# A change to a kernel

A Trainium2 kernel in raw Bass. Each change is traced through the code before it is run; then its result is given, and at the end why.

## The inputs

From the reference program:

~~~python
D_MODEL = 1024
BATCH = 1
SEQ = 1024
DEPTH = 1
DEC_BATCH = 8
DEC_SEQ = 4
PAST_LEN = 8192
PAGE_SIZE = 128
PLE_DIM = 256
GDN_WIDTH = D_MODEL // 2
GDN_HEAD_DIM = 128
GDN_HEADS = GDN_WIDTH // GDN_HEAD_DIM
GDN_QKV_DIM = 3 * GDN_WIDTH
GDN_CONV = 4
GDN_CHUNK = 64
SC_WIDTH = D_MODEL - GDN_WIDTH
SC_CONV = 3
D_FF = 4 * D_MODEL
EPS = 1e-6
OFF_QKV = 0
OFF_A = OFF_QKV + GDN_QKV_DIM
OFF_B = OFF_A + GDN_HEADS
OFF_Z = OFF_B + GDN_HEADS
OFF_SC_B = OFF_Z + GDN_WIDTH
OFF_SC_C = OFF_SC_B + SC_WIDTH
OFF_SC_H = OFF_SC_C + SC_WIDTH
IN_DIM = OFF_SC_H + SC_WIDTH
kernel_name = "hymba_gdn_shortconv_decode_step"
_drawn_inputs = setup_inputs
def setup_inputs(seed: int = 0) -> dict:
    key = jax.random.key(seed)
    ks = jax.random.split(key, 24)
    f32 = jnp.float32
    nrm = lambda k_, shape, scale: jax.random.normal(k_, shape, f32) * scale
    gain = lambda k_, shape: 1.0 + 0.02 * jax.random.normal(k_, shape, f32)
    a_init = jax.random.uniform(ks[10], (DEPTH, GDN_HEADS), f32, 1.0, 16.0)
    dt = jnp.exp(jax.random.uniform(ks[11], (DEPTH, GDN_HEADS), f32, np.log(1e-3), np.log(1e-1)))
    return {
        "x_prompt": nrm(ks[0], (BATCH, SEQ, D_MODEL), 1.0),
        "x_sample": nrm(ks[1], (DEC_BATCH, DEC_SEQ, D_MODEL), 1.0),
        "state_gdn_conv": nrm(ks[2], (DEPTH, DEC_BATCH, GDN_CONV - 1, GDN_QKV_DIM), 1.0),
        "state_gdn": nrm(ks[3], (DEPTH, DEC_BATCH, GDN_HEADS, GDN_HEAD_DIM, GDN_HEAD_DIM), 0.3),
        "state_sc_conv": nrm(ks[4], (DEPTH, DEC_BATCH, SC_CONV - 1, SC_WIDTH), 1.0),
        "p_prompt": nrm(ks[5], (DEPTH, BATCH, SEQ, PLE_DIM), 1.0),
        "p_sample": nrm(ks[6], (DEPTH, DEC_BATCH, DEC_SEQ, PLE_DIM), 1.0),
        "norm_mix": gain(ks[7], (DEPTH, D_MODEL)),
        "w_in": nrm(ks[8], (DEPTH, D_MODEL, IN_DIM), D_MODEL ** -0.5),
        "w_conv_qkv": nrm(ks[9], (DEPTH, GDN_CONV, GDN_QKV_DIM), GDN_CONV ** -0.5),
        "a_log": jnp.log(a_init),
        "dt_bias": dt + jnp.log(-jnp.expm1(-dt)),
        "w_gdn_norm": gain(ks[12], (DEPTH, GDN_HEAD_DIM)),
        "w_conv_sc": nrm(ks[13], (DEPTH, SC_CONV, SC_WIDTH), SC_CONV ** -0.5),
        "w_out": nrm(ks[14], (DEPTH, D_MODEL, D_MODEL), D_MODEL ** -0.5),
        "norm_mlp": gain(ks[15], (DEPTH, D_MODEL)),
        "w_up": nrm(ks[16], (DEPTH, D_MODEL, D_FF), D_MODEL ** -0.5),
        "w_down": nrm(ks[17], (DEPTH, D_FF, D_MODEL), D_FF ** -0.5),
        "norm_ple": gain(ks[18], (DEPTH, D_MODEL)),
        "w_ple_gate": nrm(ks[19], (DEPTH, D_MODEL, D_MODEL), D_MODEL ** -0.5),
        "w_ple_proj": nrm(ks[20], (DEPTH, PLE_DIM, D_MODEL), PLE_DIM ** -0.5),
        "norm_f": gain(ks[21], (D_MODEL,)),
    }
def setup_inputs(seed=0):
    import zlib
    import numpy as np
    out = dict(_drawn_inputs(seed))
    spreads = {}
    factors = {'w_gdn_norm': 8.0, 'norm_mlp': 3.749, 'norm_ple': 8.0, 'norm_f': 2.747}
    for name, (base, spread) in spreads.items():
        noise = np.random.default_rng([zlib.crc32(name.encode()), seed]).standard_normal(out[name].shape)
        drawn = base * np.exp(spread * noise) if base else spread * noise
        out[name] = jnp.asarray(drawn.astype(out[name].dtype))
    for name, factor in factors.items():
        out[name] = (out[name] * factor).astype(out[name].dtype)
    return out
~~~

## The kernel

This version passes the check below. Parts that the changes do not touch are left out, as marked.

~~~python
import concourse.bass as bass
from concourse import mybir
from contextlib import ExitStack
P = 128
D = 1024
KD = D // P
TP = 1024
NB = 8
NT = 4
TS = NB * NT
T = TP + TS
TH = T // 3
NTT = TP // P
H = 4
GW = H * P
QKV = 3 * GW
NQ = QKV // P
SCW = D - GW
NSC = SCW // P
CW = 4
SW = 3
PAD = CW - 1
SEG = PAD + NT
PRE = PAD + TP + NB * SEG
CV = PRE - PAD
FF = 4 * D
FC = 4
NFC = FF // P // FC
PLE = 256
KP = PLE // P
EPS = 1e-6
OFF_A = QKV
OFF_Z = OFF_A + 2 * H
OFF_SB = OFF_Z + GW
OFF_SC = OFF_SB + SCW
OFF_SH = OFF_SC + SCW
QSCALE = float(P) ** -0.5
LEVELS = 7
NPAR = NTT + 1
STEPS = (["begin0", "prep_norm0", "prep_kk0", "prep_norm1", "prep_kk1", "prep_x0", "prep_x1"]
         + [f"{w}{x}_{l}" for l in range(1, LEVELS) for w, x in (("y", 0), ("y", 1), ("z", 0), ("z", 1))]
         + [f"{s}{x}" for x in range(2) for s in ("s_in", "s_solve", "s_out", "s_norm")])
BODY_MM = 4 * KD * 9
FILL = {"begin0": 50, "prep_norm0": 38, "prep_norm1": 38, "prep_kk0": 16, "prep_kk1": 18, "prep_x0": 4, "prep_x1": 2,
# ... lines 45 to 49 left out
def fill_range(step):
    at = sum(FILL[s] for s in STEPS[:STEPS.index(step)])
    return at, at + FILL[step]
def thirds_after(step):
    a, b = fill_range(step)
    return [t for t in range(12) if a < 24 * (t + 1) <= b]
# ... lines 56 to 81 left out
        self.evacuated = sem("evacuated")
# ... lines 83 to 159 left out
        self.sq_made = sem("sq_made")
        self.ssq_added = sem("ssq_added")
# ... lines 162 to 173 left out
        self.p_lo_made = sem("p_lo_made")
        self.gate_made = sem("gate_made")
        self.x_scaled = sem("x_scaled")
        self.rt_mm = sem("rt_mm")
        self.rt_root = sem("rt_root")
        self.rt_ready = sem("rt_ready")
        self.y_turned = sem("y_turned")
        self.y_act = sem("y_act")
        self.y_dve = sem("y_dve")
def trunk(nc, x_p, x_s, st_qkv, st_gdn, st_sc, p_p, p_s, norm_mix, w_in, w_cq, a_log, dt_bias, w_gn, w_cs,
# ... lines 184 to 186 left out
    ALU, ACT = mybir.AluOpType, mybir.ActivationFunctionType
    MUL, ADD, SUB, MAX, MIN = ALU.mult, ALU.add, ALU.subtract, ALU.max, ALU.min
    ds = bass.ds
    z_dram = nc.dram_tensor("z_spill", (H, P, T), f32, kind="Internal").ap()
    y_dram = nc.dram_tensor("ysc_spill", (NSC * P, T), f32, kind="Internal").ap()
# ... lines 192 to 198 left out
    with ctx:
        def sb(name, shape, dt=f32, scope=ctx):
            return scope.enter_context(nc.sbuf_tensor(name, shape, dt))
        def sem(name):
            return ctx.enter_context(nc.semaphore(name))
# ... lines 204 to 208 left out
        ident = sb("ident", [P, P])
        ones = sb("ones", [P, P])
# ... lines 211 to 214 left out
        n_fin = sb("n_fin", [P, KD])
        eps = sb("eps", [P, 1])
        gnw = sb("gnw", [P, 1])
        r_tok = sb("r_tok", [P, NPAR])
# ... lines 219 to 250 left out
        S = sb("S", [P, H, P], scope=mixer)
        Tb = [sb(f"Tb{i}", [P, H, P], scope=mixer) for i in range(5)]
        kn = [sb(f"kn{x}", [P, H, P], scope=mixer) for x in range(2)]
        AT = [sb(f"AT{x}", [P, H, P], scope=mixer) for x in range(2)]
        PT = [sb(f"PT{x}", [P, H, P], scope=mixer) for x in range(2)]
        qg = [sb(f"qg{x}", [P, H, P], scope=mixer) for x in range(2)]
        X = [sb(f"X{x}", [P, H, P], scope=mixer) for x in range(2)]
        XT = [sb(f"XT{x}", [P, H, P], scope=mixer) for x in range(2)]
# ... lines 259 to 268 left out
        xres = sb("xres", [P, KD, T], scope=tail)
        ssq = sb("ssq", [P, T], scope=tail)
        tm = [sb(f"tm{i}", [P, TH], scope=tail) for i in range(2)]
        sq = [sb(f"sq{i}", [P, TH], scope=tail) for i in range(2)]
# ... lines 273 to 278 left out
        p_hi = sb("p_hi", [P, KP, T], f32r, scope=ple)
        p_lo = sb("p_lo", [P, KP, T], f32r, scope=ple)
        p_tok = [sb(f"p_tok{t}", [P, PLE], scope=ple) for t in range(NTT + 1)]
        gate = sb("gate", [P, H, T], scope=ple)
        y_tok = [sb(f"y_tok{i}", [P, D], scope=ple) for i in range(3)]
        ple.close()
        pg = [ctx.enter_context(nc.psum_tensor(f"pg{i}", [P, 512], f32)) for i in range(3)]
        bk = [ctx.enter_context(nc.psum_tensor(f"bk{i}", [P, 512], f32)) for i in range(5)]
# ... lines 287 to 289 left out
        y_sent = [sem(f"y_sent{i}") for i in range(3)]
        sm = Signals(sem)
        def at(base, p=0, step=1):
            return base if isinstance(p, int) and p == 0 else p * step + base
        def twelfths(b, p, q):
            return at(12 * b + q, p, 24)
        def cols(n):
            return slice(n * TH, (n + 1) * TH)
        def tokens(t):
            return P if t < NTT else TS
        def heads(ap):
            return ap.rearrange("p (h t) -> p h t", h=H)
        def spread(ap, n):
            return ap[:, :, None].to_broadcast([ap.shape[0], ap.shape[1], n])
        def samples(ap):
            return ap[:, PAD + TP:PRE].rearrange("p (b s) -> p b s", s=SEG)
        def sample_cv(ap):
            return samples(ap)[:, :, 0:NT]
        def flat(ap):
            return ap[:, :, :].rearrange("p h t -> p (h t)")
        SMALL = H * TS
        def hsmall(ap):
            return ap.rearrange("p (h t) -> p h t", h=H)
        U_QKV, U_B, U_OUT = 1, 1 + NQ, 1 + NQ + 16
        U_MLP = U_OUT + KD
        U_PLE = U_MLP + 8 * NFC
        N_UNITS = U_PLE + 10
        def up_unit(c):
            return U_MLP if c == 0 else U_MLP + 4 + 8 * (c - 1)
        def down_unit(c):
            return U_MLP + 8 * (c + 1) if c < NFC - 1 else U_MLP + 8 * NFC - 4
        MLP_ORDER = [("up", 0)]
        for _c in range(NFC):
            if _c + 1 < NFC:
                MLP_ORDER.append(("up", _c + 1))
            MLP_ORDER.append(("down", _c))
        WIDE = 2 * P
        CHAIN_ABS, CHAIN_LOG_A, CHAIN_G = 3, 20, 23
        PARAMS = 16 * (6 + CW + SW)
        ZEROED = 5
        STATES_OUT = 16 * (1 + 6 + 2)
        MASKS = 1
        block = ctx.enter_context(nc.Block())
        @block.sync
        def _(sp):
            def load_w(b, p, src, kt):
                if b >= 2 or not isinstance(p, int):
                    sp.wait_ge(sm.w_lo_made, at(b - 1, p, 2))
                dst = w_raw[b % 2][:, :, :].rearrange("p (k d) m -> p k (d m)", k=kt)
                sp.dma_start(dst, src).then_inc(raw_in[b % 2], 16)
            for t in range(NTT + 1):
                src = x_p[0, t * P:(t + 1) * P, :] if t < NTT else x_s.rearrange("b t d -> (b t) d")
                sp.dma_start(x_tok[t][0:tokens(t), :], src).then_inc(x_loaded[t], 16)
                if t == 0:
                    sp.dma_start(n_mix[:, :], norm_mix[0].rearrange("(k p) -> p k", p=P),
# ... lines 345 to 350 left out
            def load(dst, src):
                sp.dma_start(dst, src, allow_slow_non_contiguous=True).then_inc(sm.params_in, 16)
# ... lines 353 to 407 left out
            def load_xcol(x, i):
                f = ds(i * WIDE + x * P, P)
                sp.dma_start(x_col[x][:, 0:NTT, :], x_p[0].rearrange("(t p) d -> p t d", p=P)[:, :, f]) \
                    .then_inc(xcol_in[x], 16)
                sp.dma_start(x_col[x][0:TS, NTT, :], x_s.rearrange("b t d -> (b t) d")[:, f]) \
                    .then_inc(xcol_in[x], 16)
# ... lines 414 to 458 left out
        def _(pe):
            mm, turn = nc.tensor.matmul, nc.tensor.transpose
            def group(b, p, q, s, bank, terms):
                if 12 * b + q - 2 * s > 0:
                    pe.wait_ge(sm.evacuated, twelfths(b, p, q - 2 * s))
                for i, (w, a) in enumerate(terms):
                    last = mm(pg[bank][:, 0:TH], w, a, start=i == 0, stop=i == len(terms) - 1)
                last.then_inc(sm.mm_done, s)
            def panel_ready(b, p):
                pe.wait_ge(sm.w_lo_made, at(b + 1, p, 2))
            def parts(slot, kt, d, hi, lo, n):
                wh = w_hi[slot][:, :, :].rearrange("p (k d) m -> p k d m", k=kt)
                wl = w_lo[slot][:, :, :].rearrange("p (k d) m -> p k d m", k=kt)
                out = []
                for k in range(kt):
                    out += [(wh[:, k, d, :], hi[:, k, cols(n)]), (wh[:, k, d, :], lo[:, k, cols(n)]),
                            (wl[:, k, d, :], hi[:, k, cols(n)])]
                return out
            def unit(b, p, kt, hi, lo, ready=None, banks_out=None, then=None):
                panel_ready(b, p)
                per = KD // kt
                for d in range(per):
                    for n in range(3):
                        if ready is not None and d == 0:
                            pe.wait_ge(*ready(n))
                        if banks_out is not None and d == 0:
                            pe.wait_ge(sm.evacuated, banks_out[n])
                        s = 4 // per
                        group(b, p, (3 * d + n) * s, s, n, parts(b % 2, kt, d, hi, lo, n))
                        if then is not None and d == 0 and n == 1:
                            then()
# ... lines 490 to 556 left out
                def per_head(f):
                    for h in range(H):
                        last = f(h, slice(h * P, (h + 1) * P))
                    return last
# ... lines 561 to 621 left out
                    def out_head(h, s):
                        mm(bk[1][:, s], S[:, h, :], qg[x][:, h, :], start=True, stop=False)
                        return mm(bk[1][:, s], Tb[1][:, h, :], PT[x][:, h, :], start=False, stop=True)
# ... lines 625 to 632 left out
            def hs(h):
                return slice(h * TS, (h + 1) * TS)
# ... lines 635 to 657 left out
            def against_state(h):
                for b in range(NB):
                    c = (h * NB + b) * 8
                    last = mm(bk[4][:, c:c + 8], S_in[:, h, b, :], T4[0][:, c:c + 8], start=True, stop=True)
                return last
# ... lines 663 to 696 left out
            def state_product(i):
                pe.wait_ge(sm.q_pool, 6 + i)
                if i >= 4:
                    pe.wait_ge(sm.s_out_made, i - 3)
                mm(bk[i % 4][:, :], T4[0][0:TS, i // 2 * P:(i // 2 + 1) * P], by_seq[i % 4][0:TS, :, :],
                   start=True, stop=True).then_inc(sm.q_pe, 1)
# ... lines 703 to 726 left out
            def out_unit(x, i):
                b = U_OUT + x
                panel_ready(b, i)
                for n in range(3):
                    if not isinstance(i, int) or x > 0:
                        group(b, i, 4 * n, 4, n, parts(b % 2, KD, 0, act_hi, act_lo, n))
                    pe.wait_ge(sm.consts_made, 3)
                    pe.wait_ge(xcol_in[x], at(32, i, 32))
                    for t, a, e, c in pieces[n]:
                        last = turn(bk[n][:, c:c + e - a], x_col[x][a:e, t, :], ident[a:e, a:e])
                    last.then_inc(sm.xcol_turned if n == 2 else sm.xcol_turned3, 1)
# ... lines 738 to 743 left out
            def sum_squares():
                for n in range(3):
                    last = mm(bk[n][:, 0:TH], ones[:, :], ssq[:, cols(n)], start=True, stop=True)
                last.then_inc(sm.rms_mm, 1)
            def mlp_sums():
                pe.wait_ge(sm.ssq_added, 2 + 3 * KD)
                pe.wait_ge(sm.evacuated, 12 * U_MLP)
                sum_squares()
            def p_turns():
                pe.wait_ge(sm.p_loaded, 16 * (NTT + 1))
                pe.wait_ge(sm.rms_ready, 6)
                for k in range(KP):
                    for t in range(NTT):
                        turn(bk[2 * k + t // 4][:, (t % 4) * P:(t % 4 + 1) * P],
                             p_tok[t][:, k * P:(k + 1) * P], ident[:, :])
                for k in range(KP):
                    last = turn(bk[4][:, k * TS:(k + 1) * TS], p_tok[NTT][0:TS, k * P:(k + 1) * P],
                                ident[0:TS, 0:TS])
                last.then_inc(sm.p_turned, 1)
            def ple_sums():
                pe.wait_ge(sm.ssq_added, 2 + 6 * KD)
                sum_squares()
            for kind, c in MLP_ORDER:
# ... lines 767 to 772 left out
                elif kind == "up":
                    pe.wait_ge(sm.evacuated, 12 * u - 2)
                    with pe.Fori(0, FC // 2) as i:
                        for x in range(2):
# ... lines 777 to 780 left out
                            unit(u + x, i, FC, u_hi[c % 2], u_lo[c % 2],
                                 lambda n: (sm.u_lo_made, 2 + 3 * FC * (c + 1)))
            for hf in range(2):
                u = U_PLE + 5 * hf
                for i in range(2):
                    for x in range(2):
                        unit(u + x, i, KD, act_hi, act_lo, lambda n: (sm.split_lo, 3 * KD + KD * (n + 1)),
                             banks_out=[12 * u - (2, 1)[hf] * (2 - n) for n in range(3)] if i == x == 0 else None,
                             then={(0, 0, 0): ple_sums, (0, 1, 1): p_turns}.get((hf, i, x)))
                unit(u + 4, 0, KP, p_hi, p_lo, lambda n: (sm.p_lo_made, 6))
            pe.wait_ge(sm.ssq_added, 2 + 9 * KD)
            for t in range(NTT + 1):
                n = tokens(t)
                last = mm(bk[4][0:n, t:t + 1], ssq[:, t * P:t * P + n], ones[:, 0:1], start=True, stop=True)
            last.then_inc(sm.rt_mm, 1)
            pe.wait_ge(sm.x_scaled, 3 * KD)
            for t in range(NTT + 1):
                n = tokens(t)
                if t >= 2:
                    pe.wait_ge(sm.y_act, t - 1)
                    pe.wait_ge(sm.y_dve, t - 1)
                for k in range(KD):
                    last = turn(bk[2 * (t % 2) + k // 4][0:n, (k % 4) * P:(k % 4 + 1) * P],
                                xres[:, k, t * P:t * P + n], ident[:, :])
                last.then_inc(sm.y_turned, 1)
        @block.scalar
        def _(act):
            def op(out, in_, func, **kw):
                return nc.scalar.activation(out, in_, func, **kw)
            def split_w(b, p):
                if b >= 2:
                    act.wait_ge(sm.mm_done, twelfths(b - 1, p, 0))
                act.wait_ge(raw_in[b % 2], at(16 * (b // 2 + 1), p, 16))
                act.wait_ge(sm.consts_made, 3)
                op(w_hi[b % 2][:, :, :], w_raw[b % 2][:, :, :], ACT.Copy).then_inc(sm.w_hi_made, 1)
            def unit_done(b, p):
                if b + 2 + (2 * p if isinstance(p, int) else 0) < N_UNITS:
                    split_w(b + 2, p)
# ... lines 819 to 834 left out
            act.wait_ge(sm.x_squared, NTT + 1)
            op(r_tok[:, :], r_tok[:, :], ACT.Sqrt, scale=1.0 / D, bias=eps[:, 0:1]).then_inc(sm.x_root, 1)
            split_w(1, 0)
            act.wait_ge(sm.st_turned, 1)
# ... lines 839 to 852 left out
            act.wait_ge(sm.params_in, PARAMS)
            op(beta[:, :, :], par[:, :, H:2 * H], ACT.Exp, scale=-1.0).then_inc(sm.ab_exp, 1)
            op(alog[:, :], alog[:, :], ACT.Exp).then_inc(sm.ab_exp, 1)
            act.wait_ge(sm.chain, CHAIN_ABS)
            op(t_b[:, :, :], t_b[:, :, :], ACT.Exp, scale=-1.0).then_inc(sm.ab_exp, 1)
            with act.Fori(0, NQ // 2) as i:
                for x in range(2):
# ... lines 860 to 875 left out
                def chunk_cols(x):
                    return ds(j * 2 * P + x * P, P)
                def squares(x):
                    op(Tb[0][:, :, :], qkv[:, 0:H, chunk_cols(x)], ACT.Square).then_inc(sm.squared, 1)
                    op(Tb[1][:, :, :], qkv[:, H:2 * H, chunk_cols(x)], ACT.Square).then_inc(sm.squared, 1)
# ... lines 881 to 932 left out
            F = [flat(b) for b in Tb]
# ... lines 934 to 977 left out
            def rms(scale_count):
                act.wait_ge(sm.rms_mm, scale_count)
                for n in range(3):
                    op(r_b[:, cols(n)], bk[n][:, 0:TH], ACT.Ln, scale=1.0 / D, bias=eps[:, 0:1]) \
                        .then_inc(sm.rms_log, 1)
                for n in range(3):
                    act.wait_ge(sm.rms_log, 3 * scale_count)
                    op(r_b[:, cols(n)], r_b[:, cols(n)], ACT.Exp, scale=-0.5).then_inc(sm.rms_ready, 1)
            def split_x(gain, n):
                for k in range(KD):
                    op(act_hi[:, k, cols(n)], xres[:, k, cols(n)], ACT.Copy, scale=gain[:, k:k + 1]) \
                        .then_inc(sm.split_hi, 1)
# ... lines 990 to 992 left out
            def out_pair(i):
                last = isinstance(i, int)
                for x in range(2):
                    b = U_OUT + x
                    def residual(n):
                        act.wait_ge(sm.xcol_turned if n == 2 else sm.xcol_turned3,
                                    at(x + 1, i, 2) if n == 2 else at(2 * x + n + 1, i, 4))
                        act.wait_ge(sm.consts_made, 3)
                        op(xres[:, ds(2 * i + x, 1), cols(n)].rearrange("p a t -> p (a t)"), bk[n][:, 0:TH],
                           ACT.Copy).then_inc(sm.xr_copied, 1)
# ... lines 1003 to 1008 left out
                    for n in range(3):
                        g = 3 * x + n
                        if n == 2:
                            unit_done(b, i)
                        act.wait_ge(sm.evacuated, twelfths(b, i, 4 * n + 4))
                        act.wait_ge(sm.ssq_added, at(g + 1, i, 6))
                        if x == 0:
                            op(token[:, 16 + n:17 + n], token[:, 13:14], ACT.Copy)
                        op(sq[g % 2][:, :], x_flat[:, ds(i * 2 * T + x * T + n * TH, TH)], ACT.Square) \
                            .then_inc(sm.sq_made, 1)
                        if splits:
                            split_x(n_mlp, n)
# ... lines 1021 to 1027 left out
            for kind, c in MLP_ORDER:
                u = up_unit(c) if kind == "up" else down_unit(c)
                if kind == "up":
                    with act.Fori(0, FC // 2) as i:
                        for x in range(2):
                            for n in range(3):
                                g = 3 * x + n
                                base = ups + g + 1
                                act.wait_ge(sm.evacuated, twelfths(u + x, i, 4 * n + 4))
                                act.wait_ge(sm.u_lo_made, at(base, i, 6))
                                op(sq[g % 2][:, :], tm[g % 2][:, :], ACT.Square).then_inc(sm.usq_made, 1)
                                act.wait_ge(sm.usq_made, at(2 + base, i, 6))
                                if c >= 2 and n == 0:
                                    act.wait_ge(sm.mm_done, 12 * (down_unit(c - 2) + 4))
                                act.wait_ge(sm.consts_made, 3)
                                op(u_hi[c % 2][:, ds(2 * i + x, 1), cols(n)].rearrange("p a t -> p (a t)"),
                                   sq[g % 2][:, :], ACT.Copy).then_inc(sm.u_hi_made, 1)
                            unit_done(u + x, i)
                    ups += 3 * FC
# ... lines 1047 to 1050 left out
                else:
                    for i in range(2):
                        for x in range(2):
                            for g in range(6):
                                act.wait_ge(sm.evacuated, twelfths(u + x, i, 2 * g + 2))
                                act.wait_ge(sm.ssq_added, at(3 * KD + 6 * x + g + 1, i, 12))
                                op(sq[g % 2][:, :], xres[:, 4 * i + 2 * x + g // 3, cols(g % 3)], ACT.Square) \
                                    .then_inc(sm.sq_made, 1)
                                if i == x == 1 and g >= 3:
                                    split_x(n_ple, g - 3)
                            unit_done(u + x, i)
            rms(2)
            def p_high():
                act.wait_ge(sm.p_turned, 1)
                for k in range(KP):
                    for i in range(2):
                        op(p_hi[:, k, i * 512:(i + 1) * 512], bk[2 * k + i][:, :], ACT.Copy) \
                            .then_inc(sm.p_hi_made, 1)
                for k in range(KP):
                    op(p_hi[:, k, TP:T], bk[4][:, k * TS:(k + 1) * TS], ACT.Copy).then_inc(sm.p_hi_made, 1)
            for hf in range(2):
                u = U_PLE + 5 * hf
                def gates(i):
                    for x in range(2):
                        for n in range(3):
                            act.wait_ge(sm.evacuated, twelfths(u + x, i, 4 * n + 4))
                            act.wait_ge(sm.consts_made, 3)
                            op(gate[:, ds(2 * i + x, 1), cols(n)].rearrange("p a t -> p (a t)"),
                               tm[(3 * x + n) % 2][:, :], ACT.Sigmoid).then_inc(sm.gate_made, 1)
                            if (hf, i, x, n) == (0, 1, 1, 1):
                                p_high()
                        unit_done(u + x, i)
                for i in range(2):
                    gates(i)
                for g in range(12):
                    k = 4 * hf + g // 3
                    act.wait_ge(sm.x_made, 12 * hf + g + 1)
                    act.wait_ge(sm.ssq_added, 6 * KD + 12 * hf + g + 1)
                    op(sq[g % 2][:, :], xres[:, k, cols(g % 3)], ACT.Square).then_inc(sm.sq_made, 1)
                    act.wait_ge(sm.sq_made, 6 * KD + 12 * hf + g + 1)
                    op(xres[:, k, cols(g % 3)], xres[:, k, cols(g % 3)], ACT.Copy, scale=n_fin[:, k:k + 1]) \
                        .then_inc(sm.x_scaled, 1)
                unit_done(u + 4, 0)
            act.wait_ge(sm.rt_mm, 1)
            op(r_tok[:, 0:NTT], bk[4][:, 0:NTT], ACT.Sqrt, scale=1.0 / D, bias=eps[:, 0:1]).then_inc(sm.rt_root, 1)
            op(r_tok[0:TS, NTT:NPAR], bk[4][0:TS, NTT:NPAR], ACT.Sqrt, scale=1.0 / D, bias=eps[0:TS, 0:1]) \
                .then_inc(sm.rt_root, 1)
            act.wait_ge(sm.rt_ready, 1)
            for t in range(NTT + 1):
                n = tokens(t)
                act.wait_ge(sm.y_turned, t + 1)
                if t >= 3:
                    act.wait_ge(y_sent[t % 3], 16 * (t // 3))
                op(y_tok[t % 3][0:n, 0:512], bk[2 * (t % 2)][0:n, :], ACT.Copy, scale=r_tok[0:n, t:t + 1]) \
                    .then_inc(sm.y_act, 1)
        @block.vector
        def _(dve):
            tt, ts_, stt = nc.vector.tensor_tensor, nc.vector.tensor_scalar, nc.vector.scalar_tensor_tensor
            def split_w(b, p):
                dve.wait_ge(sm.w_hi_made, at(b + 1, p, 2))
                tt(w_lo[b % 2][:, :, :], w_raw[b % 2][:, :, :], w_hi[b % 2][:, :, :].bitcast(f32), SUB) \
                    .then_inc(sm.w_lo_made, 1)
            def unit_done(b, p):
                if b + 2 + (2 * p if isinstance(p, int) else 0) < N_UNITS:
                    split_w(b + 2, p)
            def product_ready(b, p, q):
                dve.wait_ge(sm.mm_done, twelfths(b, p, q))
            steps = [0]
            def link(ins):
                steps[0] += 1
                ins.then_inc(sm.chain, 1)
                dve.wait_ge(sm.chain, steps[0])
# ... lines 1123 to 1137 left out
            dve.wait_ge(sm.x_root, 1)
            nc.vector.reciprocal(r_tok[:, :], r_tok[:, :]).then_inc(sm.r_made, 1)
            dve.wait_ge(sm.r_made, 1)
            dve.wait_ge(sm.xlo_odd, NTT + 1)
            dve.wait_ge(sm.xlo_even, NTT + 1)
            for i in range(2):
                tt(Tb[i][:, :, :], ident[:, None, :].to_broadcast([P, 4, P]), spread(r_tok[:, 4 * i:4 * i + 4], P),
                   MUL).then_inc(sm.rdiag_made, 1)
            ts_(Tb[2][0:TS, 0, 0:TS], ident[0:TS, 0:TS], r_tok[0:TS, NTT:NPAR], None, MUL).then_inc(sm.rdiag_made, 1)
            split_w(1, 0)
            dve.wait_ge(sm.r_ready, 3)
            for n in range(3):
                product_ready(0, 0, 4 * n + 4)
                tt(cv[0][0:8, cols(n)], pg[n][0:8, 0:TH], r_b[0:8, cols(n)], MUL).then_inc(sm.evacuated, 4)
            unit_done(0, 0)
            dve.wait_ge(sm.ab_copied, 2)
# ... lines 1154 to 1173 left out
            def to_columns(buf, n, b, p, inc):
                a = n * TH
                e = min(a + TH, TP)
                last = tt(buf[:, PAD + a:PAD + e], pg[n][:, 0:e - a], r_b[:, a:e], MUL)
                if n == 2:
                    last = tt(samples(buf)[:, :, PAD:SEG], pg[n][:, e - a:TH].rearrange("p (b t) -> p b t", t=NT),
                              r_b[:, TP:T].rearrange("p (b t) -> p b t", t=NT), MUL)
                last.then_inc(sm.evacuated, inc)
# ... lines 1182 to 1192 left out
                    def tap(w):
                        return cq_w[:, j, w:w + 1].rearrange("p a w -> p (a w)")
# ... lines 1195 to 1205 left out
            def chunk(ap, c):
                return ap[:, c, :].rearrange("p a h -> p (a h)")
# ... lines 1208 to 1235 left out
                def diagonal(x):
                    tt(X[x][:, :, :], ident[:, None, :].to_broadcast([P, H, P]),
                       spread(chunk(g_tok, ds(2 * j + x, 1)), P), MUL).then_inc(sm.diag_made, 1)
# ... lines 1239 to 1298 left out
            F = [flat(b) for b in Tb]
# ... lines 1300 to 1319 left out
            def by_sequence(ap):
                return ap.rearrange("p (hb t) -> p hb t", t=NT)
# ... lines 1322 to 1362 left out
            def split_x(gain, n, count):
                for k in range(KD):
                    dve.wait_ge(sm.split_hi, count + KD * n + k + 1)
                    stt(act_lo[:, k, cols(n)], xres[:, k, cols(n)], gain[:, k:k + 1],
                        act_hi[:, k, cols(n)].bitcast(f32), MUL, SUB).then_inc(sm.split_lo, 1)
            def rows(ap):
                return ap.rearrange("p a t -> p (a t)")
            def out_pair(i):
                for x in range(2):
                    b = U_OUT + x
                    for n in range(3):
                        product_ready(b, i, 4 * n + 4)
                        dve.wait_ge(sm.xr_copied, at(3 * x + n + 1, i, 6))
                        x_t = rows(xres[:, ds(2 * i + x, 1), cols(n)])
                        tt(x_t, x_t, pg[n][:, 0:TH], ADD).then_inc(sm.evacuated, 4)
                        if isinstance(i, int) and x == 1:
                            split_x(n_mlp, n, 0)
                    unit_done(b, i)
# ... lines 1381 to 1384 left out
            for kind, c in MLP_ORDER:
                u = up_unit(c) if kind == "up" else down_unit(c)
                if kind == "up":
                    with dve.Fori(0, FC // 2) as i:
                        for x in range(2):
                            for n in range(3):
# ... lines 1391 to 1395 left out
                                stt(tm[g % 2][:, :], pg[n][:, 0:TH], 0.0, r_b[:, cols(n)], MAX, MUL) \
                                    .then_inc(sm.evacuated, 4)
                                dve.wait_ge(sm.u_hi_made, at(ups + g + 1, i, 6))
                                k = ds(2 * i + x, 1)
                                tt(rows(u_lo[c % 2][:, k, cols(n)]), sq[g % 2][:, :],
                                   rows(u_hi[c % 2][:, k, cols(n)]).bitcast(f32), SUB).then_inc(sm.u_lo_made, 1)
                            unit_done(u + x, i)
                    ups += 3 * FC
                else:
                    def down_pair(i):
                        for x in range(2):
                            for g in range(6):
                                product_ready(u + x, i, 2 * g + 2)
                                x_t = rows(xres[:, ds(4 * i + 2 * x + g // 3, 1), cols(g % 3)])
                                tt(x_t, x_t, pg[g % 3][:, 0:TH], ADD).then_inc(sm.evacuated, 2)
                                if c == NFC - 1 and i == x == 1 and g >= 3:
                                    split_x(n_ple, g - 3, 3 * KD)
                            unit_done(u + x, i)
                    if c < NFC - 1:
                        with dve.Fori(0, 2) as i:
                            down_pair(i)
                    else:
                        for i in range(2):
                            down_pair(i)
            def p_low():
                for k in range(KP):
                    for i in range(2):
                        dve.wait_ge(sm.p_hi_made, 2 * k + i + 1)
                        tt(p_lo[:, k, i * 512:(i + 1) * 512], bk[2 * k + i][:, :],
                           p_hi[:, k, i * 512:(i + 1) * 512].bitcast(f32), SUB).then_inc(sm.p_lo_made, 1)
                for k in range(KP):
                    dve.wait_ge(sm.p_hi_made, 3 * KP)
                    tt(p_lo[:, k, TP:T], bk[4][:, k * TS:(k + 1) * TS], p_hi[:, k, TP:T].bitcast(f32), SUB) \
                        .then_inc(sm.p_lo_made, 1)
            for hf in range(2):
                u = U_PLE + 5 * hf
                def gates(i):
                    for x in range(2):
                        for n in range(3):
                            g = 3 * x + n
                            if hf == 0:
                                dve.wait_ge(sm.rms_ready, 3 + n + 1)
                            product_ready(u + x, i, 4 * n + 4)
                            dve.wait_ge(sm.gate_made, at(12 * hf + g + 1, i, 6))
                            tt(tm[g % 2][:, :], pg[n][:, 0:TH], r_b[:, cols(n)], MUL).then_inc(sm.evacuated, 4)
                            if (hf, i, x, n) == (0, 1, 1, 1):
                                p_low()
                        unit_done(u + x, i)
                for i in range(2):
                    gates(i)
                dve.wait_ge(sm.gate_made, 12 * (hf + 1) + 2)
                for g in range(12):
                    product_ready(u + 4, 0, g + 1)
                    tt(tm[g % 2][:, :], pg[g % 3][:, 0:TH], gate[:, g // 3, cols(g % 3)], MUL).then_inc(sm.evacuated, 1)
                    dve.wait_ge(sm.evacuated, twelfths(u + 4, 0, g + 1))
                    x_t = xres[:, 4 * hf + g // 3, cols(g % 3)]
                    tt(x_t, x_t, tm[g % 2][:, :], ADD).then_inc(sm.x_made, 1)
                unit_done(u + 4, 0)
            dve.wait_ge(sm.rt_root, 2)
            nc.vector.reciprocal(r_tok[:, :], r_tok[:, :]).then_inc(sm.rt_ready, 1)
            dve.wait_ge(sm.rt_ready, 1)
            for t in range(NTT + 1):
                n = tokens(t)
                dve.wait_ge(sm.y_turned, t + 1)
                if t >= 3:
                    dve.wait_ge(y_sent[t % 3], 16 * (t // 3))
                ts_(y_tok[t % 3][0:n, 512:D], bk[2 * (t % 2) + 1][0:n, :], r_tok[0:n, t:t + 1], None, MUL) \
                    .then_inc(sm.y_dve, 1)
        @block.gpsimd
        def _(pool):
            tt, copy = nc.gpsimd.tensor_tensor, nc.gpsimd.tensor_copy
            nc.gpsimd.memset(ident[:, :], 0.0).then_inc(sm.made, 1)
            nc.gpsimd.memset(ones[:, :], 1.0).then_inc(sm.consts_made, 1)
            nc.gpsimd.memset(eps[:, :], EPS).then_inc(sm.consts_made, 1)
            pool.wait_ge(sm.made, 1)
            nc.gpsimd.affine_select(out=ident[:, :], in_=ident[:, :], compare_op=ALU.not_equal, fill=1.0,
                                    base=0, pattern=[[-1, P]], channel_multiplier=1).then_inc(sm.consts_made, 1)
            nc.gpsimd.memset(r_tok[:, :], 1.0).then_inc(sm.r_tok_set, 1)
            nc.gpsimd.memset(token[:, 13:14], 0.0).then_inc(sm.r_tok_set, 1)
            free = [(sm.silu_made, 2), (sm.conv_step, 8), (sm.y_made, 3), (sm.last_kept, 1),
# ... lines 1476 to 1497 left out
            made = [5 + 2 * LEVELS]
            def keep(ap, base, pattern, mult):
                pool.wait_ge(sm.made, made[0])
                nc.gpsimd.affine_select(out=ap, in_=ap, compare_op=ALU.is_ge, fill=0.0, base=base,
                                        pattern=pattern, channel_multiplier=mult).then_inc(sm.made, 1)
                made[0] += 1
# ... lines 1504 to 1520 left out
            def sequences(ap, n):
                return ap.rearrange("p a (b w) -> p (a b) w", w=n)
# ... lines 1523 to 1581 left out
            def all_heads(m):
                return m[:, None, :].to_broadcast([P, H, P])
            with pool.Fori(0, NSC) as j:
                for step in STEPS:
# ... lines 1586 to 1588 left out
                    def level(l):
                        tt(Tb[2 + x][:, :, :], AT[x][:, :, :], all_heads(m_lev[l]), MUL).then_inc(sm.lt_made, 1)
# ... lines 1591 to 1603 left out
                    elif step.startswith("prep_kk"):
                        pool.wait_ge(sm.at_made, c1)
                        tt(XT[x][:, :, :], AT[x][:, :, :], all_heads(m_lev[0]), MUL).then_inc(sm.xt_made, 1)
                        pool.wait_ge(sm.xt_made, at(2 * x + 1, j, 4))
                        tt(XT[x][:, :, :], all_heads(ident), XT[x][:, :, :], SUB).then_inc(sm.xt_made, 1)
                    elif step.startswith("prep_x"):
                        level(1)
# ... lines 1611 to 1619 left out
            def small(ap):
                return hsmall(ap[0:TS, 0:SMALL])
            def small_mask(m):
                return m[0:TS, None, 0:TS].to_broadcast([TS, H, TS])
# ... lines 1624 to 1630 left out
            pool.wait_ge(sm.q_pool, 4)
            tt(small(XT0), small_mask(ident), small(XT0), SUB).then_inc(sm.q_pool, 1)
            for i in range(NSC):
                pool.wait_ge(sm.mix_y_hi, i + 1)
# ... lines 1635 to 1639 left out
            pool.wait_ge(sm.q_dve, 10)
            for i in range(2 * H):
                if i >= 4:
                    pool.wait_ge(sm.q_pe, 6 + i)
                tt(by_seq[i % 4][0:TS, :, :],
                   F2[0:TS, None, i // 2 * P:(i // 2 + 1) * P].to_broadcast([TS, 4, P]),
                   spread(m_bat[:, 4 * (i % 2):4 * (i % 2) + 4], P), MUL).then_inc(sm.q_pool, 1)
            def zero_sums():
                nc.gpsimd.memset(ssq[:, :], 0.0).then_inc(sm.ssq_zeroed, 1)
            def add_squares(g, base, i=0, step=0):
                n = g % 3
                pool.wait_ge(sm.sq_made, at(base + g + 1, i, step))
                tt(ssq[:, cols(n)], ssq[:, cols(n)], sq[g % 2][:, :], ADD).then_inc(sm.ssq_added, 1)
            pool.wait_ge(sm.sample_states_out, 16 * H)
            zero_sums()
            pool.wait_ge(sm.ssq_zeroed, 1)
            with pool.Fori(0, KD // 2) as i:
                for g in range(6):
                    add_squares(g, 0, i, 6)
            for r in range(1, 3):
                pool.wait_ge(sm.rms_mm, r)
                zero_sums()
                pool.wait_ge(sm.ssq_zeroed, r + 1)
                with pool.Fori(0, KD // 2) as i:
                    for g in range(6):
                        add_squares(g, r * 3 * KD, i, 6)
def kernel(**inputs):
    import numpy as np
    import concourse.bacc as bacc
    from concourse.bass_utils import run_bass_kernel_spmd as run
    nc = bacc.Bacc("TRN2", target_bir_lowering=False, num_devices=1)
    names = ["x_prompt", "x_sample", "state_gdn_conv", "state_gdn", "state_sc_conv", "p_prompt", "p_sample",
             "norm_mix", "w_in", "w_conv_qkv", "a_log", "dt_bias", "w_gdn_norm", "w_conv_sc", "w_out",
             "norm_mlp", "w_up", "w_down", "norm_ple", "w_ple_gate", "w_ple_proj", "norm_f"]
    outs = [(1, TP, D), (NB, NT, D), (1, 1, PAD, QKV), (1, 1, H, P, P), (1, 1, SW - 1, SCW),
            (1, NB, PAD, QKV), (1, NB, H, P, P), (1, NB, SW - 1, SCW)]
    arrays, args = {}, []
    for name in names:
        a = np.ascontiguousarray(inputs[name])
        if name in ("w_in", "w_out", "w_up", "w_down", "w_ple_gate", "w_ple_proj"):
            a = a.reshape(a.shape[1:])
        arrays[f"in_{name}"] = a
        args.append(nc.dram_tensor(f"in_{name}", a.shape, mybir.dt.float32, kind="ExternalInput").ap())
    for i, shape in enumerate(outs):
        args.append(nc.dram_tensor(f"out_{i}", shape, mybir.dt.float32, kind="ExternalOutput").ap())
    trunk(nc, *args)
    r = run(nc, [arrays], core_ids=[0])
    return tuple(r.results[0][f"out_{i}"] for i in range(len(outs)))
~~~

## The check

Each version is built for the chip and then run in the instruction-level simulator with its race detector on. The run must end, and the outputs must be finite and agree with the reference within bounds. A version can fail by a data race, a semaphore race, a deadlock, NaN or inf, wrong values, a read of memory that it has not written, or a refusal by the build. The simulator fills memory that was never written with NaN and refuses most reads of bytes that still belong to an earlier tile. The race detector takes semaphore waits and drains, with what follows from them, as order. Queue order serves between TensorE's matmuls and transposes, except in the row-tile case below; on another engine it does not order a compute instruction's write after an earlier compute instruction's read, whatever the distance. It also counts as data races, when nothing orders them, two engines on one PSUM bank and 32-partition quadrant, reads included; two matmuls from different row tiles of one tiling mode into one bank and quadrant; and two Pool instructions in which different Q7 cores both read or both write the same 16 partitions, the cores being counted from each operand's start partition. A wait on an engine's compute instruction covers its earlier compute instructions. Most reads of SBUF or PSUM bytes last written under another tensor's name are refused, padding included.

## Change 1, to the kernel above

~~~diff
--- before.py
+++ after.py
@@ -323,6 +323,9 @@
             if _c + 1 < NFC:
                 MLP_ORDER.append(("up", _c + 1))
             MLP_ORDER.append(("down", _c))
+        LAST_TILES = (range(0, 2), range(2, 5), range(5, NTT + 1))
+        def last_product(hf, g):
+            return (g // 3, g % 3) if hf == 0 else (g % 4, g // 4)
         WIDE = 2 * P
         CHAIN_ABS, CHAIN_LOG_A, CHAIN_G = 3, 20, 23
         PARAMS = 16 * (6 + CW + SW)
@@ -787,22 +790,35 @@
                         unit(u + x, i, KD, act_hi, act_lo, lambda n: (sm.split_lo, 3 * KD + KD * (n + 1)),
                              banks_out=[12 * u - (2, 1)[hf] * (2 - n) for n in range(3)] if i == x == 0 else None,
                              then={(0, 0, 0): ple_sums, (0, 1, 1): p_turns}.get((hf, i, x)))
-                unit(u + 4, 0, KP, p_hi, p_lo, lambda n: (sm.p_lo_made, 6))
-            pe.wait_ge(sm.ssq_added, 2 + 9 * KD)
-            for t in range(NTT + 1):
-                n = tokens(t)
-                last = mm(bk[4][0:n, t:t + 1], ssq[:, t * P:t * P + n], ones[:, 0:1], start=True, stop=True)
-            last.then_inc(sm.rt_mm, 1)
-            pe.wait_ge(sm.x_scaled, 3 * KD)
-            for t in range(NTT + 1):
-                n = tokens(t)
-                if t >= 2:
-                    pe.wait_ge(sm.y_act, t - 1)
-                    pe.wait_ge(sm.y_dve, t - 1)
-                for k in range(KD):
-                    last = turn(bk[2 * (t % 2) + k // 4][0:n, (k % 4) * P:(k % 4 + 1) * P],
-                                xres[:, k, t * P:t * P + n], ident[:, :])
-                last.then_inc(sm.y_turned, 1)
+                if hf == 0:
+                    unit(u + 4, 0, KP, p_hi, p_lo, lambda n: (sm.p_lo_made, 6))
+            def last_norm(third):
+                pe.wait_ge(sm.ssq_added, 2 + 6 * KD + 12 + 4 * (third + 1))
+                if third > 0:
+                    pe.wait_ge(sm.rt_root, third)
+                for t in LAST_TILES[third]:
+                    n = tokens(t)
+                    last = mm(bk[4][0:n, t:t + 1], ssq[:, t * P:t * P + n], ones[:, 0:1], start=True, stop=True)
+                last.then_inc(sm.rt_mm, 1)
+                pe.wait_ge(sm.x_scaled, 12 + 4 * (third + 1))
+                for t in LAST_TILES[third]:
+                    n = tokens(t)
+                    if t >= 2:
+                        pe.wait_ge(sm.y_act, t - 1)
+                        pe.wait_ge(sm.y_dve, t - 1)
+                    for k in range(KD):
+                        last = turn(bk[2 * (t % 2) + k // 4][0:n, (k % 4) * P:(k % 4 + 1) * P],
+                                    xres[:, k, t * P:t * P + n], ident[:, :])
+                    last.then_inc(sm.y_turned, 1)
+            b = U_PLE + 9
+            panel_ready(b, 0)
+            for g in range(12):
+                d, n = last_product(1, g)
+                group(b, 0, g, 1, g % 3, parts(b % 2, KP, d, p_hi, p_lo, n))
+                if g == 7:
+                    last_norm(0)
+            last_norm(1)
+            last_norm(2)
         @block.scalar
         def _(act):
             def op(out, in_, func, **kw):
@@ -1060,6 +1076,22 @@
                                     split_x(n_ple, g - 3)
                             unit_done(u + x, i)
             rms(2)
+            def last_norm(third):
+                tiles = LAST_TILES[third]
+                a, e = tiles[0], min(tiles[-1] + 1, NTT)
+                act.wait_ge(sm.rt_mm, third + 1)
+                op(r_tok[:, a:e], bk[4][:, a:e], ACT.Sqrt, scale=1.0 / D, bias=eps[:, 0:1]).then_inc(sm.rt_root, 1)
+                if third == 2:
+                    op(r_tok[0:TS, NTT:NPAR], bk[4][0:TS, NTT:NPAR], ACT.Sqrt, scale=1.0 / D, bias=eps[0:TS, 0:1]) \
+                        .then_inc(sm.rt_root, 1)
+                act.wait_ge(sm.rt_ready, third + 1)
+                for t in tiles:
+                    n = tokens(t)
+                    act.wait_ge(sm.y_turned, t + 1)
+                    if t >= 3:
+                        act.wait_ge(y_sent[t % 3], 16 * (t // 3))
+                    op(y_tok[t % 3][0:n, 0:512], bk[2 * (t % 2)][0:n, :], ACT.Copy, scale=r_tok[0:n, t:t + 1]) \
+                        .then_inc(sm.y_act, 1)
             def p_high():
                 act.wait_ge(sm.p_turned, 1)
                 for k in range(KP):
@@ -1083,26 +1115,19 @@
                 for i in range(2):
                     gates(i)
                 for g in range(12):
-                    k = 4 * hf + g // 3
+                    d, n = last_product(hf, g)
+                    k = 4 * hf + d
                     act.wait_ge(sm.x_made, 12 * hf + g + 1)
                     act.wait_ge(sm.ssq_added, 6 * KD + 12 * hf + g + 1)
-                    op(sq[g % 2][:, :], xres[:, k, cols(g % 3)], ACT.Square).then_inc(sm.sq_made, 1)
+                    op(sq[g % 2][:, :], xres[:, k, cols(n)], ACT.Square).then_inc(sm.sq_made, 1)
                     act.wait_ge(sm.sq_made, 6 * KD + 12 * hf + g + 1)
-                    op(xres[:, k, cols(g % 3)], xres[:, k, cols(g % 3)], ACT.Copy, scale=n_fin[:, k:k + 1]) \
+                    op(xres[:, k, cols(n)], xres[:, k, cols(n)], ACT.Copy, scale=n_fin[:, k:k + 1]) \
                         .then_inc(sm.x_scaled, 1)
+                    if (hf, g) == (1, 9):
+                        last_norm(0)
                 unit_done(u + 4, 0)
-            act.wait_ge(sm.rt_mm, 1)
-            op(r_tok[:, 0:NTT], bk[4][:, 0:NTT], ACT.Sqrt, scale=1.0 / D, bias=eps[:, 0:1]).then_inc(sm.rt_root, 1)
-            op(r_tok[0:TS, NTT:NPAR], bk[4][0:TS, NTT:NPAR], ACT.Sqrt, scale=1.0 / D, bias=eps[0:TS, 0:1]) \
-                .then_inc(sm.rt_root, 1)
-            act.wait_ge(sm.rt_ready, 1)
-            for t in range(NTT + 1):
-                n = tokens(t)
-                act.wait_ge(sm.y_turned, t + 1)
-                if t >= 3:
-                    act.wait_ge(y_sent[t % 3], 16 * (t // 3))
-                op(y_tok[t % 3][0:n, 0:512], bk[2 * (t % 2)][0:n, :], ACT.Copy, scale=r_tok[0:n, t:t + 1]) \
-                    .then_inc(sm.y_act, 1)
+            last_norm(1)
+            last_norm(2)
         @block.vector
         def _(dve):
             tt, ts_, stt = nc.vector.tensor_tensor, nc.vector.tensor_scalar, nc.vector.scalar_tensor_tensor
@@ -1417,6 +1442,19 @@
                     else:
                         for i in range(2):
                             down_pair(i)
+            def last_norm(third):
+                tiles = LAST_TILES[third]
+                dve.wait_ge(sm.rt_root, (1, 2, 4)[third])
+                v = r_tok[:, tiles[0]:tiles[-1] + 1]
+                nc.vector.reciprocal(v, v).then_inc(sm.rt_ready, 1)
+                dve.wait_ge(sm.rt_ready, third + 1)
+                for t in tiles:
+                    n = tokens(t)
+                    dve.wait_ge(sm.y_turned, t + 1)
+                    if t >= 3:
+                        dve.wait_ge(y_sent[t % 3], 16 * (t // 3))
+                    ts_(y_tok[t % 3][0:n, 512:D], bk[2 * (t % 2) + 1][0:n, :], r_tok[0:n, t:t + 1], None, MUL) \
+                        .then_inc(sm.y_dve, 1)
             def p_low():
                 for k in range(KP):
                     for i in range(2):
@@ -1445,22 +1483,17 @@
                     gates(i)
                 dve.wait_ge(sm.gate_made, 12 * (hf + 1) + 2)
                 for g in range(12):
+                    d, n = last_product(hf, g)
                     product_ready(u + 4, 0, g + 1)
-                    tt(tm[g % 2][:, :], pg[g % 3][:, 0:TH], gate[:, g // 3, cols(g % 3)], MUL).then_inc(sm.evacuated, 1)
+                    tt(tm[g % 2][:, :], pg[g % 3][:, 0:TH], gate[:, d, cols(n)], MUL).then_inc(sm.evacuated, 1)
                     dve.wait_ge(sm.evacuated, twelfths(u + 4, 0, g + 1))
-                    x_t = xres[:, 4 * hf + g // 3, cols(g % 3)]
+                    x_t = xres[:, 4 * hf + d, cols(n)]
                     tt(x_t, x_t, tm[g % 2][:, :], ADD).then_inc(sm.x_made, 1)
+                    if (hf, g) == (1, 9):
+                        last_norm(0)
                 unit_done(u + 4, 0)
-            dve.wait_ge(sm.rt_root, 2)
-            nc.vector.reciprocal(r_tok[:, :], r_tok[:, :]).then_inc(sm.rt_ready, 1)
-            dve.wait_ge(sm.rt_ready, 1)
-            for t in range(NTT + 1):
-                n = tokens(t)
-                dve.wait_ge(sm.y_turned, t + 1)
-                if t >= 3:
-                    dve.wait_ge(y_sent[t % 3], 16 * (t // 3))
-                ts_(y_tok[t % 3][0:n, 512:D], bk[2 * (t % 2) + 1][0:n, :], r_tok[0:n, t:t + 1], None, MUL) \
-                    .then_inc(sm.y_dve, 1)
+            last_norm(1)
+            last_norm(2)
         @block.gpsimd
         def _(pool):
             tt, copy = nc.gpsimd.tensor_tensor, nc.gpsimd.tensor_copy
@@ -1646,8 +1679,8 @@
                    spread(m_bat[:, 4 * (i % 2):4 * (i % 2) + 4], P), MUL).then_inc(sm.q_pool, 1)
             def zero_sums():
                 nc.gpsimd.memset(ssq[:, :], 0.0).then_inc(sm.ssq_zeroed, 1)
-            def add_squares(g, base, i=0, step=0):
-                n = g % 3
+            def add_squares(g, base, i=0, step=0, third=None):
+                n = g % 3 if third is None else third
                 pool.wait_ge(sm.sq_made, at(base + g + 1, i, step))
                 tt(ssq[:, cols(n)], ssq[:, cols(n)], sq[g % 2][:, :], ADD).then_inc(sm.ssq_added, 1)
             pool.wait_ge(sm.sample_states_out, 16 * H)
@@ -1660,9 +1693,12 @@
                 pool.wait_ge(sm.rms_mm, r)
                 zero_sums()
                 pool.wait_ge(sm.ssq_zeroed, r + 1)
-                with pool.Fori(0, KD // 2) as i:
+                with pool.Fori(0, KD // 2 if r == 1 else 2) as i:
                     for g in range(6):
                         add_squares(g, r * 3 * KD, i, 6)
+            for g in range(12):
+                pool.wait_ge(sm.ssq_added, 2 + 6 * KD + 12 + g)
+                add_squares(g, 6 * KD + 12, third=last_product(1, g)[1])
 def kernel(**inputs):
     import numpy as np
     import concourse.bacc as bacc
~~~

### Trace

1. The diff in order.
   - New names `LAST_TILES` (tiles 0-1, 2-4, 5-8) and `last_product`.
   - PE: unit `U_PLE + 9` is unrolled by thirds. `last_norm` uses `ssq`, `bk[4]`, `bk[0..3]`, `rt_mm`, `rt_root`, `x_scaled` and `y_turned`.
   - ACT: square roots on slices of `r_tok`, `y_tok` left halves, and `xres` indexed by `(d, n)`.
   - DVE: reciprocals by slice, `y_tok` right halves, and `gate`/`xres` by `(d, n)`.
   - Pool: the third sum loop is cut to two trips, followed by twelve unrolled additions.

2. Columns. `TH` is 352, so the thirds are 0:352, 352:704 and 704:1056. Tiles 0-1 end at 256, inside third 0. Tiles 2-4 span 256:640, needing thirds 0 and 1. Tiles 5-8 span 640:1056. No tile group reaches past its third.

3. Do all engines agree on the order of products in half 1? PE, ACT, DVE and Pool all take `last_product(1, g)` = `(g % 4, g // 4)`. For g = 0, 5, 11 it gives (0,0), (1,1), (3,2), and all 12 pairs occur once. In half 0 it gives `(g // 3, g % 3)`, matching `unit` (d outer, n inner) and Pool's `g % 3`.

4. Bank reuse in `pg`. `group(b, 0, g, 1, g % 3, ...)` waits for `evacuated >= 12b + g - 2`. At g = 3 that is 12b + 1, the evacuation of g = 0 from bank 0. At g = 11 it is 12b + 9, that of g = 8 from bank 2. At g = 0 the value 12b - 2 lies above 12b - 4, so with steps of 4 the whole previous unit must be evacuated. DVE reads `pg[g % 3]` too. `panel_ready(b, 0)` is kept. The dropped `p_lo_made` wait was already met at 6 on this queue in half 0, and nothing rewrites `p_hi` or `p_lo` afterwards.

5. Pool counts. `ssq_added` is 2 + 48 before the last round. Two trips of six bring 62. The new loop waits for 62 + g and then `sq_made >= 60 + g + 1`. ACT reaches 48 + 12 + g + 1 with its Square, the same number. The total is 74, the old 2 + 9·8. Four consecutive additions now touch the same third. Is that read-after-write ordered? `pool.wait_ge(sm.ssq_added, 2 + 6 * KD + 12 + g)` demands the completion of the previous addition, so yes.

6. `sq[g % 2]` reuse: ACT waits for `ssq_added >= 61 + g`, which is 62 + (g - 1): Pool has finished addition g - 2. At g = 9 the value is 70, addition 7. The buffer is free.

7. DVE `tm[g % 2]`: mul g overwrites what add g - 2 read. At g - 1 DVE waited on `evacuated` for mul g - 1, a completion that covers the earlier add. The inserted `last_norm(0)` sits after add 9, before mul 10, and alters nothing in this chain.

8. PE `last_norm(0)` after group 7 waits for 66: additions 0-3, all of third 0. It reads `ssq` 0:256 while Pool writes 352 upward: disjoint bytes. `x_scaled >= 16` is 12 from half 0 plus g = 0-3, hence k 0-7 are all scaled in third 0. Later DVE adds and ACT scalings hit thirds 1 and 2 only. Third 1 asks for 70 and 20, third 2 for 74 and 24. Each pair covers the columns read.

9. PSUM `bk[4]`: matmuls put columns 0-1, then ACT reads `bk[4][:, 0:2]`. Could the matmuls of third 1 collide with that read? `pe.wait_ge(sm.rt_root, third)` requires 1, the Sqrt of third 0. Third 2 requires 2, the Sqrt of third 1. DVE does not read `bk[4]` here. The Trainium skill's PSUM page says `first_mm` clears bits and not data over the bank, so finished columns keep their values and nothing accumulates onto them. Earlier readers of `bk[4]`, `p_high` and `p_low`, are covered by `p_lo_made` 6.

10. `bk[0..3]`: tile 0 uses banks 0-1 and tile 1 banks 2-3; their last readers ended before `p_lo_made` 6. Tile 2 waits for `y_act` and `y_dve` at 1, tile 4 at 3, tile 8 at 7. Each is the tile that used the same banks two before, so ACT and DVE reads are both finished.

11. `r_tok`. ACT increments `rt_root` to 1, 2, then 3 and 4; DVE waits for `(1, 2, 4)`. In third 2, `a, e` = 5, 8, and the separate op fills column 8 on partitions 0:32. DVE inverts 5:9 on 128 partitions. The remaining partitions of column 8 were given values by Pool's `memset(r_tok, 1.0)` and are not used by tile 8 (`0:n`, n = 32). In third 0 and 1 the slices 0:2 and 2:5 match. ACT scales wait for `rt_ready >= third + 1`; DVE waits on its own reciprocal. ACT's write to columns 2:5 and DVE's reads of 0:2 do not overlap.

12. Deadlock. PE stops after group 7 for work of g ≤ 3 on DVE, ACT and Pool, all fed by groups already issued. It then issues groups 8 and 9; 9 needs evacuation count 7. ACT's g = 9 needs `x_made` from DVE g = 9, which precedes DVE's `last_norm(0)`. DVE then waits for `rt_root` 1; ACT, having passed g = 9, gets `rt_mm` 1 from PE and supplies it. ACT waits for `rt_ready` 1, which DVE supplies, and both find `y_turned` at 2. Neither needs `y_sent` for t < 3. Groups 10 and 11 need counts 8 and 9, present by DVE g = 8.

13. Continuing, PE `last_norm(1)` needs 70, 20 and `rt_root` 1. Tile 4 needs `y_act` 3 and `y_dve` 3, that is tile 2 in `last_norm(1)` of both engines. Those come after g = 10 and 11, which need no later PE work. ACT's g = 11 needs `ssq_added` 72, addition 9. Third 2 needs 74, which Pool reaches from `sq_made` 72. No cycle appears.

14. `y_tok` is written earlier than before. Its bytes may follow the MLP buffers, whose down products all completed before the PLE products evacuated by DVE. The SP lines that send `y_tok` are left out; `y_act` and `y_dve` still rise once per tile in the same order, and `y_sent[t % 3] >= 16 * (t // 3)` is unchanged.

15. Legality: per-partition `eps` bias, slices of fp32, PSUM reads by ACT and DVE only, each with one PSUM input. The name `b` on PE and the names `d, n` on ACT and DVE shadow nothing that a printed closure reads.

16. Forecast: every count closes. The riskiest new access is PE writing `bk[4]` for third 1 near ACT's read of third 0, closed by `pe.wait_ge(sm.rt_root, third)`; next is Pool's repeated addition, closed by its own wait. The version is expected to pass, with the residual risk in the unseen SP lines.

Verdict before the run: it passes the check (chance of passing: 91 in 100).

### Result

The version passed the check.

## Why change 1 passed

A near version failed with a data race:

~~~text
RaceCondition: Single-core race (core 0)
READ(ssq) without proper synchronization with prior op WRITE(ssq) which is Pool instruction #351, but this READ is only synchronized with Pool instructions through #350.
Prior Instruction I-12757 :  PL TensorTensor wait:S[sq_made]>=61 out=[dt.float32@ssq_set:[[1056, 128], [1, 352]]] in=[dt.float32@ssq_set:[[1056, 128], [1, 352]], dt.float32@sq0_set:[[352, 128], [1, 352]]] op=AluOpType.add  update:S[ssq_added]++1
[cut]
~~~

From that version to this one:

~~~diff
--- before.py
+++ after.py
@@ -1698,4 +1698,5 @@
                         add_squares(g, r * 3 * KD, i, 6)
             for g in range(12):
+                pool.wait_ge(sm.ssq_added, 2 + 6 * KD + 12 + g)
                 add_squares(g, 6 * KD + 12, third=last_product(1, g)[1])
 def kernel(**inputs):
~~~

The easiest place to break is Pool's running sum. In the old order `n = g % 3` sent neighbouring additions to different thirds. Addition g read the columns that addition g-3 wrote, and ACT's `act.wait_ge(sm.ssq_added, 6 * KD + 12 * hf + g + 1)` before its Square already made `sq_made` imply that addition g-2 had finished.

In half 1, `last_product(1, g)` returns `g // 4` as the third, so four additions in a row read and write the same 352 columns of `ssq`. ACT's chain still reaches only g-2, one short of what addition g needs.

The line `pool.wait_ge(sm.ssq_added, 2 + 6 * KD + 12 + g)` supplies the missing step. At g = 1 it asks for 63, the count that addition 0 produces.

The near version lacks only that line. Its message names the Pool addition with `wait:S[sq_made]>=61`, which is g = 0, as the write, and says that the next read is synchronized only through instruction #350, not #351. The reader is likely addition 1, since the message does not print it.

The deciding rule is the message's: on Pool, queue order did not count for a read after a write. The Trainium skill's GPSIMD page describes stale reads when a different core wrote the partitions. Here each core rereads its own, so harm on a chip without the line is not shown.

The trace in hindsight. The forecast was right. Step 5 decided it: it asked whether four consecutive additions to one third are ordered and closed this with the added Pool wait, which is exactly the line missing from the near version. Step 6's count, addition g - 2 finished, explains why ACT's chain alone is too short. Step 14 rested on left-out SP lines and on a guess about where `y_tok` lies ("may follow the MLP buffers"); the pass shows that neither hid a fault the simulator reports, but not where `y_tok` lies. The pass likewise bears out the `bk[4]` order of step 9 and the absence of a cycle in steps 12 and 13; it says nothing about a chip.

To carry over. When a reordering makes consecutive Pool accumulations hit the same columns, recount how far back the existing semaphore chain reaches; a chain that covers addition g-2 suffices for rotating thirds but not for back-to-back updates of one third.
